# A change to a kernel

A Trainium2 kernel in raw Bass. Each change is traced through the code before it is run; then its result is given, and at the end why.

## The inputs

From the reference program:

~~~python
D_MODEL = 1024
BATCH = 1
SEQ = 256
DEPTH = 2
HEAD_DIM = 64
ROPE_DIM = HEAD_DIM // 4
ROPE_THETA = 500000.0
NORM_EPS = 1e-6
Q_BLOCK = 128
D_FF = 4 * D_MODEL
A_HEADS = 8
A_NOPE = HEAD_DIM - ROPE_DIM
A_KV_RANK = 256
IDX_HEADS = 8
IDX_DIM = 64
TOPK_MAX = 256
B_HEADS = 8
C_HEADS = 16
C_KV_GROUPS = 2
C_HPG = C_HEADS // C_KV_GROUPS
CMP_LEN = 32
CMP_STRIDE = 16
CMP_HIDDEN = 2 * HEAD_DIM
SEL_LEN = 64
SEL_N_MAX = 16
WINDOW = 512
N_BRANCH = 3
FORCE_SCORE = 1e4
AB_WIDTHS = (A_HEADS * HEAD_DIM, A_KV_RANK, ROPE_DIM, IDX_HEADS * IDX_DIM, IDX_DIM, IDX_HEADS,
             B_HEADS * HEAD_DIM, B_HEADS * HEAD_DIM, B_HEADS * HEAD_DIM, B_HEADS)
AB_IN = sum(AB_WIDTHS)
C_WIDTHS = (C_HEADS * HEAD_DIM,) + (C_KV_GROUPS * HEAD_DIM,) * 6 + (C_HEADS * N_BRANCH,)
C_IN = sum(C_WIDTHS)
MIX_WIDTH_AB = (A_HEADS + B_HEADS) * HEAD_DIM
MIX_WIDTH_C = C_HEADS * HEAD_DIM
N_EVEN = (DEPTH + 1) // 2
N_ODD = DEPTH // 2
DEPTH_2 = 1
N_MIXERS = 2
EXPAND = 2
EPS = 1e-6
def setup_inputs(seed=0):
    out = dict(first_inputs(seed))
    for name, value in second_inputs(seed + 1).items():
        if name != "x":
            out[name + "_2"] = value
    return out
def setup_inputs(seed=0):
    import zlib
    import numpy as np
    out = dict(_drawn_inputs(seed))
    spreads = {}
    factors = {'a_kv_norm': 8.0,
     'a_kidx_norm': 3.246,
     'c_b_gate': 4.165,
     'c_pe_k': 21.963,
     'c_pe_v': 8.0,
     'l0_norm_g_2': 3.899,
     'l0_q_norm_g_2': 8.0,
     'l0_k_norm_g_2': 8.0,
     'l0_lam_q1_2': 8.0,
     'l0_lam_k1_2': 8.0,
     'l0_lam_q2_2': 32.544,
     'l0_lam_k2_2': 26.04,
     'l0_head_norm_g_2': 23.799}
    for name, (base, spread) in spreads.items():
        noise = np.random.default_rng([zlib.crc32(name.encode()), seed]).standard_normal(out[name].shape)
        drawn = base * np.exp(spread * noise) if base else spread * noise
        out[name] = __import__('jax').numpy.asarray(drawn.astype(out[name].dtype))
    for name, factor in factors.items():
        out[name] = (out[name] * factor).astype(out[name].dtype)
    return out
~~~

## The kernel

This version passes the check below. Parts that the changes do not touch are left out, as marked.

~~~python
from contextlib import ExitStack
import numpy as np
import concourse.bass as bass
from concourse import mybir
F32 = mybir.dt.float32
F32R = mybir.dt.float32r
ALU = mybir.AluOpType
ACT = mybir.ActivationFunctionType
AX = mybir.AxisListType
P = 128
SEQ = 256
T = SEQ // P
# ... lines 13 to 43 left out
STEPS = 4
HPS = L_HEADS // STEPS
# ... lines 46 to 68 left out
UPS = 20
U_P = U_L + UPS - 4
UNITS = U_L + UPS * STEPS
TPP, PASSES = 10, 3
assert UPS % RAW == UPS % SPLIT == 0 and 2 * TPP == UPS and TPP * PASSES == FT - 2
# ... lines 74 to 77 left out
H_END = H_F + 4 * (STEPS - 1)
KEYS = P + SEQ
def l_unit(s):
    return U_L if s == 0 else U_P + UPS * (s - 1)
# ... lines 82 to 143 left out
    i, before = step
    return at(before * per + n, i, per)
def program(nc, x, stream, consts_d, cols_d, rows_d, sel_d, out):
    with ExitStack() as ctx:
# ... lines 148 to 234 left out
        l_squared, l_sums, l_rsqrt, l_normed = (sem(f"l_{n}") for n in ("squared", "sums", "rsqrt", "normed"))
# ... lines 236 to 333 left out
        def act_split(act, u, i=None):
            act.wait_ge(landed[u % RAW], at(16 * (u // RAW + 1), i, 16 * UPS // RAW))
            if u >= SPLIT:
                act.wait_ge(w_used, at(u - SPLIT + 1, i, UPS))
            nc.scalar.activation(wh[:, u % SPLIT, :], raw[:, u % RAW, :], ACT.Copy).then_inc(w_hi, 1)
        def dve_split(dve, u, i=None):
            dve.wait_ge(w_hi, at(u + 1, i, UPS))
# ... lines 341 to 380 left out
        def evac(eng, g, u_end, t, dst, scale, w, i=None, view=None):
            eng.wait_ge(w_used, at(u_end, i, UPS))
# ... lines 383 to 430 left out
        def z_out(z, n, dst, scale=None, bank=None):
            bank = pair[z % 2] if bank is None else bank
            d, s = dst.rearrange("p c s -> p (c s)"), bank[:, 0:n * SEQ]
            if z % 2 == 0:
                ins = nc.scalar.activation(d, s, ACT.Copy, scale=1.0 if scale is None else scale)
            elif scale is None:
                ins = nc.vector.tensor_copy(d, s)
            else:
                ins = nc.vector.tensor_scalar(d, s, scale, None, ALU.mult)
            ins.then_inc((z_act, z_dve)[z % 2], 1)
        def z_free(eng, z):
            if z >= 2:
                eng.wait_ge((z_act, z_dve)[z % 2], z // 2)
        fl = sml[:, 16:32].rearrange("p (t h) -> p t h", t=T)
        fe = sml[:, 32:48].rearrange("p (t h) -> p t h", t=T)
        lsg = sml[:, 48:64].rearrange("p (t h) -> p t h", t=T)
        wix = sml[:, 64:80].rearrange("p (t h) -> p t h", t=T)
        gate = sml[:, 96:192]
        gate_t = gate.rearrange("p (t b c) -> p t b c", t=T, b=3)
        vaf = va[:, :, :].rearrange("p t d -> p (t d)")
        xw = vaf[:, 0:2 * NJ * CG * N_CMP]
        xw_split = xhl[:, KD:KD + 4, :, :].rearrange("p c a s -> p (c a s)")
        xw_h = xw_split[:, 0:2 * NJ * CG * N_CMP]
        xw_l = xw_split[:, 2 * NJ * CG * N_CMP:4 * NJ * CG * N_CMP]
        pc = vaf[:, 0:T * C_HEADS * N_CMP]
        pct = vaf[0:HPG * N_CMP, 512:1024]
        vcb = ka[:, :, :, :].rearrange("p t h d -> p (t h d)")[0:HPG * N_CMP, 0:HPG * HD]
        kct = sml[:, 310:310 + CG * N_CMP]
        gx, gy = hr[0:CG * N_CMP, 0, :], hr[0:CG * N_CMP, 1, :]
        gk = sml[:, 450:480]
        gvr = hq[:, 0, 0:HPG * N_CMP]
        cmx = sml[:, 480:480 + T * C_HEADS]
        qss3, qrs3 = (sml[:, c:c + 32].rearrange("p (t h) -> p t h", t=T) for c in (208, 240))
        def spare(j):
            return (QK[:, 8 + 4 * j:12 + 4 * j, :].rearrange("p c s -> p (c s)")
                    .rearrange("p (t d) -> p t d", t=T))
        neg_lam, gain_col = sml[:, 303:304], col[:, G_HN:G_HN + 1]
        def o_ss(hd):
            return sml[:, 272 + 2 * hd:274 + 2 * hd]
        def o_eps(hd):
            return sml[:, 200 + 2 * hd:202 + 2 * hd]
        def o_rs(hd):
            return sml[:, 280 + 2 * hd:282 + 2 * hd]
        def tab(hd):
            return va[:, hd % 2, 0:KEYS]
        def prob(hd, a):
            return pr[:, a, :] if hd % 2 == 0 else o_tok[:, a, 512:512 + KEYS]
        def wt(hd):
# ... lines 479 to 494 stand in the diff
        STEPS_C = C_HEADS
        def c_keys(g):
            return QK[:, B_PAD + 2 * g:B_PAD + 2 * g + 2, :]
        FLOOR = -1e20
        def c_bank(st, t):
            return (pair, acc)[t][st % 2][:, 0:2 * (t + 1) * P]
        def c_pt(st, a):
            return (pt, pt2)[st % 2][:, a, :]
        def c_mix(st):
            return hr[:, st % 2, :].rearrange("p (a t d) -> p a t d", a=2, t=T)
        def c_stat(tile, st):
            return tile[:, 2 * st:2 * st + 2, :]
        WAKE = 12
        opening = (pair[0], pair[1], ptp, misc)
        @block.sync
        def _(sp):
            for t in range(T):
                nc.sync.dma_start(h[:, t, :], x[t]).then_inc(x_in, 16)
            def load(r, u):
                nc.sync.dma_start(raw[:, r, :], stream[u]).then_inc(landed[r], 16)
            for r in range(RAW):
                load(r, r)
            nc.sync.dma_start(cst[:, P:], consts_d[:, P:]).then_inc(c_in, 16)
            nc.sync.dma_start(sel_stage, sel_d).then_inc(sel_in, 16)
            nc.sync.dma_start(row[:, :], rows_d).then_inc(c_in, 16)
            with sp.Fori(0, UNITS // RAW - 1) as lap:
                for r in range(RAW):
                    sp.wait_ge(w_lo, lap * RAW + (r + 1))
                    load(r, lap * RAW + (r + RAW))
            for u in range(UNITS // RAW * RAW, UNITS):
                sp.wait_ge(w_lo, u - RAW + 1)
                load(u % RAW, u)
            for half in range(2):
                hs = slice(half * 512, (half + 1) * 512)
                for t in range(T):
                    sp.wait_ge(h_done, H_END - 3 + 2 * half + t)
                    nc.sync.dma_start(out[t][:, hs], h[:, t, hs]).then_inc(stored, 16)
            sp.wait_ge(stored, 2 * 16 * T)
        @block.tensor
        def _(pe):
            mm = nc.tensor.matmul
            def blocks(z0, blks, js, ready):
                for j in js:
                    ready(j)
                    z_free(pe, z0 + j)
                    pe_turn_z(pe, z0 + j, blks[2 * j:2 * j + 2])
            def keep_clock(bank, n):
                for _ in range(n):
# ... lines 543 to 553 left out
            def mlp(f0, u0, b, h0, next_b, next_h0):
                def up(f, u, i=None, blocks_k=range(KD)):
                    if blocks_k[0] == 0:
                        pe.wait_ge(w_lo, at(u + 1, i, UPS))
# ... lines 558 to 578 left out
                def down_ready(f, u, i=None):
                    pe.wait_ge(w_lo, at(u + 1, i, UPS))
# ... lines 581 to 919 left out
            mlp(FT, U_M1, 5, H_M0, 6, H_C)
            E0 = left(G_L)
            turns = {"weights": 0, "outputs": 0}
            def need(signal, n):
                if n > 0:
                    pe.wait_ge(signal, n)
            def ptp_free():
                need(l_w_out, turns["weights"])
                need(l_o_lo, turns["outputs"])
            def l_scores(s, hd):
                if hd == 0:
                    pe.wait_ge(z_act, z_count(s, 2))
                    pe.wait_ge(z_dve, z_count(s, 3))
                for a in range(2):
                    need(masked, 8 * s + 2 * hd + a - 1)
                    pe_scores(2 * hd + a, hd, 4 + hd, a)
            def l_turn_weights(s, hd):
                pe.wait_ge(l_weights, HPS * s + hd + 1)
                ptp_free()
                pe_turn_p(wt(hd)).then_inc(l_w_turned, 1)
                turns["weights"] += 1
            def l_mix(s, hd):
                pe.wait_ge(l_w_out, HPS * s + hd + 1)
                need(l_o_done, HPS * s + hd)
                if hd == 0:
                    pe.wait_ge(ev_act, E0 + 4 * s + 3)
                    pe.wait_ge(ev_dve, E0 + 4 * s + 3)
                v0 = 2 * GW + VDIM * hd
                pe_pv(misc, pt[:, hd % 2, :], lambda c: Y[:, c, v0:v0 + VDIM], VDIM).then_inc(l_pv_done, 1)
            def l_turn_output(s, hd):
                pe.wait_ge(l_o_done, HPS * s + hd + 1)
                if s < FAST:
                    ptp_free()
                elif hd > 0:
                    pe.wait_ge(masked, 8 * s + 8)
                    need(l_o_lo, HPS * s + (hd - 1 if hd == 3 else 0))
                for t in range(T):
                    last = nc.tensor.transpose(o_bank(s, hd)[:, t * P:(t + 1) * P],
                                               o_tok[:, t, hd * VDIM:(hd + 1) * VDIM], ident)
                last.then_inc(l_o_turned, 1)
                turns["outputs"] += s < FAST
            def l_turn_heads(s, j0):
                pe.wait_ge(l_normed, 2 * s + j0 // 2 + 1)
                if j0 == 0:
                    need(masked, 8 * s)
                else:
                    pe.wait_ge(z_act, z_count(s, 0))
                    pe.wait_ge(z_dve, z_count(s, 1))
# ... lines 968 to 982 stand in the diff
                    l_scores(FAST, (12, 14, 16, 17).index(u))
                if u == 14:
                    l_turn_weights(FAST, 0)
                if u == 15:
                    l_mix(FAST, 0)
                if u == 16:
                    l_turn_weights(FAST, 1)
                if u == 18:
                    l_mix(FAST, 1)
                    l_turn_output(FAST, 0)
                    l_turn_weights(FAST, 2)
            def behind(s, u):
# ... lines 995 to 1001 stand in the diff
                    attend_fast(u)
            def project(s):
                for j in range(4):
                    def free(j=j):
                        if j > 1:
                            pe.wait_ge(ev_act, E0 + 4 * s + j - 1)
                            pe.wait_ge(ev_dve, E0 + 4 * s + j - 1)
                        elif s == 1:
                            pe.wait_ge(ev_act, E0 + j + 3)
                            pe.wait_ge(ev_dve, E0 + j + 3)
                        elif s > 1:
                            pe.wait_ge(h_done, H_F + 4 * (s - 2) + 2 * j + 2)
                    pe_group(pe, j, l_unit(s) + 4 * j, 4, GW, free=free, block_b=6 if s == 0 and j == 0 else None,
                             after=lambda uu, j=j: behind(s, 4 * j + uu))
            def output(s):
                for half in range(2):
                    def free(half=half):
                        pe.wait_ge(ev_act, E0 + 4 * (s + 1) + half + 3)
                        pe.wait_ge(ev_dve, E0 + 4 * (s + 1) + half + 3)
                    pe_group(pe, half, l_unit(s + 1) + 16 + 2 * half, 2, GW, k0=o_block(s, 0), free=free,
                             ready=lambda uu: pe.wait_ge(l_o_lo, HPS * s + 2 * uu + 2), close=s + 1 < FAST,
                             after=lambda uu, half=half: behind(s + 1, 16 + 2 * half + uu))
            def last_output(hd, half):
                u = U_LAST + hd
                if half == 0:
                    pe.wait_ge(w_lo, u + 1)
                    pe.wait_ge(l_o_lo, HPS * FAST + hd + 1)
                k, ws = o_block(FAST, hd), slice(half * GW, (half + 1) * GW)
                for t in range(T):
                    ts = slice(t * P, (t + 1) * P)
                    last = mm3(acc[2 * half + t][:, :], xh[:, k, ts], xl[:, k, ts], wh[:, u % SPLIT, ws],
                               wl[:, u % SPLIT, ws], False, hd == HPS - 1)
                last.then_inc((l_half, w_used)[half], 1)
            project(0)
            for s in range(1, STEPS):
                project(s)
                output(s - 1)
            last_output(0, 0)
            l_mix(FAST, 2)
            l_turn_output(FAST, 1)
            last_output(0, 1)
            l_turn_weights(FAST, 3)
            last_output(1, 0)
            l_mix(FAST, 3)
            l_turn_output(FAST, 2)
            last_output(1, 1)
            last_output(2, 0)
            l_turn_output(FAST, 3)
# ... lines 1050 to 1053 left out
        def _(act):
# ... lines 1055 to 1090 left out
            def mlp(f0, u0, n, next_b, next_gain):
                def cross(f, u_end, i=None):
                    act.wait_ge(w_used, at(u_end, i, UPS))
# ... lines 1094 to 1097 left out
                def high(f, u_free, i=None):
                    act.wait_ge(sqr_done, at(f0 + f + 1, i, TPP))
                    act.wait_ge(w_used, at(u_free, i, UPS))
# ... lines 1101 to 1261 left out
                    evac(act, G_C + 3, U_CQ2 + 4, 0, Y[:, 0, CQ + GW:CQ + 2 * GW], rr(N_A1), GW)
                if it == 4:
                    act.wait_ge(z_turned, Z_C + 4)
                    z_out(Z_C + 3, 2, QK[:, 4:6, :], SCALE, acc[2])
                if it == 8:
                    act.wait_ge(dve_mid, 3)
                    s_.activation(pc[:, :], pc[:, :], ACT.Exp).then_inc(act_prep, 1)
                if it == 11:
                    for t in range(T):
                        act.wait_ge(pe_prep, 7 + t)
                        s_.activation(o_tok[:, t, 512:1024], acc[2 + t][:, :], ACT.Copy).then_inc(o_seeded, 1)
            output_and_turn(U_CO, 5, G_MLP1)
            mlp(FT, U_M1, N_M1, 6, G_L0)
            act.wait_ge(h_done, H_M1)
            act_sumsq(act, N_F, apart=True)
            for u in range(2):
                act_turn_block(act, 6, G_L0, (2 + u,))
                split(U_L + u + LEAD)
            for u in range(2, AHEAD):
                split(U_L + u + LEAD)
            E0 = left(G_L)
            def l_exponentials(s, hd):
                for a in range(2):
                    m = 2 * hd + a
                    act.wait_ge(negated, 8 * s + m + 1)
                    if HPS * s + hd >= 2:
                        act.wait_ge(l_weights, HPS * s + hd - 1)
                    for t, k0, nk in TK:
                        last = s_.activation(prob(hd, a)[:, k0:k0 + nk], sm[:, a, k0:k0 + nk], ACT.Exp,
                                             bias=nb[:, m, t:t + 1], scale=L_SCALE, accum_out=su[:, m, t:t + 1])
                    last.then_inc(exped, 1)
            def l_squares(s, hd):
                act.wait_ge(l_pv_done, HPS * s + hd + 1)
                for t in range(T):
                    o0 = t * VDIM
                    last = s_.activation(hr[:, hd % 2, o0:o0 + VDIM], misc[:, o0:o0 + VDIM], ACT.Square,
                                         accum_out=o_ss(hd)[:, t:t + 1])
                last.then_inc(l_o_squared, 1)
            def l_output_high(s, hd):
                act.wait_ge(l_o_turned, HPS * s + hd + 1)
                s_.activation(xh[:, o_block(s, hd), :], o_bank(s, hd), ACT.Copy, scale=gain_col).then_inc(l_o_hi, 1)
            def l_table_of(s, hd):
                if 2 * hd + 8 * s > 2:
                    act.wait_ge(masked, 8 * s + 2 * hd - 2)
                c = C_SLOPE + HPS * s + hd
                s_.activation(tab(hd), dist, ACT.Copy, scale=cst[:, c:c + 1]).then_inc(l_table, 1)
            def l_copy(s, hd):
                n = HPS * s + hd + 1
                act.wait_ge(l_w_turned, n)
# ... lines 1311 to 1328 stand in the diff
                if u == 16:
                    l_squares(FAST, 0)
                if u == 19:
                    l_output_high(FAST, 0)
                    l_squares(FAST, 1)
                if u in (9, 10, 14, 16):
                    l_table_of(FAST, (9, 10, 14, 16).index(u))
            def attend_fast_late(u):
                if u in (13, 15, 17, 18):
                    l_exponentials(FAST, (13, 15, 17, 18).index(u))
            def project(s, u):
                if u in (3, 7, 13, 15):
                    j = (3, 7, 13, 15).index(u)
                    if s > 0 and j == 2:
                        act.wait_ge(l_pv_done, HPS * s)
                    if s > 0 and j == 3:
                        act.wait_ge(l_o_done, HPS * s)
                    evac(act, j, l_unit(s) + 4 * j + 4, 0, Y[:, 0, j * GW:(j + 1) * GW], rr(N_L), GW)
                if u in (4, 8):
                    j = (4, 8).index(u)
# ... lines 1349 to 1356 stand in the diff
                    s_.activation(spare(2), Y[:, :, 3 * GW:4 * GW], ACT.Tanh, scale=0.5).then_inc(l_z_tanh, 1)
                for k, v in enumerate(z_turn_at(s)):
                    if u == v + 1:
                        j = 2 * k
# ... lines 1361 to 1366 stand in the diff
                    act.wait_ge(rstd_done, 6)
# ... lines 1368 to 1375 stand in the diff
                    if s == FAST:
                        attend_fast_late(u)
            split(UNITS - 1)
            l_copy(FAST, 3)
            l_squares(FAST, 2)
            l_output_high(FAST, 1)
            l_squares(FAST, 3)
            l_output_high(FAST, 2)
            l_output_high(FAST, 3)
        @block.gpsimd
        def _(pool):
            g = nc.gpsimd
            pc_ = Chain(pool, pool_c)
            g.memset(kid[:, :, :, :], 0.0)
            g.memset(decay[:].bitcast(F32), 0.0)
            g.memset(mhalf[:], -0.5)
            g.memset(mone[:], -1.0)
            g.memset(ones[:], 1.0)
            g.memset(eps[:, 0:1], EPS * HD)
            g.memset(eps[:, 1:2], EPS * VDIM)
            g.memset(zero[:].bitcast(F32), 0.0).then_inc(pool_const, 1)
            pool.wait_ge(pool_const, 1)
            def residual_rstd(n, count):
                pool.wait_ge(sq_done, count)
                pool_rsqrt(rr(n), ss(n), D, pc_.link).then_inc(rstd_done, 1)
            def mlp_rstd(n, count):
                pool.wait_ge(sq_done, count)
                pc_.link(pool_rsqrt(rr(n), ss(n), D, pc_.link))
                g.tensor_tensor(r2, rr(n), rr(n), ALU.mult).then_inc(rstd_done, 1)
            residual_rstd(N_A0, 1)
            pool.wait_ge(sel_in, 16)
            g.tensor_copy(selr[:, :, :].rearrange("p h q -> p (h q)"), sel_stage).then_inc(sel_set, 1)
            pool.wait_ge(c_in, 32)
            pool.wait_ge(ev_act, 1)
            pool.wait_ge(ev_dve, 1)
            tmp = hq[:, :, :].rearrange("p a s -> p (a s)")
            rope(g, pc_, Y[:, :, AKR:AKR + HD].unsqueeze(2), 1, tmp)
            for t in range(T):
                g.tensor_copy(ka[:, t, :, 0:ROPE], Y[:, t, AKR:AKR + ROPE].unsqueeze(1)
                              .broadcast_to([P, 8, ROPE])).then_inc(roped, 1)
            pool.wait_ge(a_stat, 1)
            pc_.link(pool_rsqrt(rr(S_CKV), ss(S_CKV), KV_RANK, pc_.link))
            pool_rsqrt(rr(S_KI), ss(S_KI), HD, pc_.link).then_inc(a_rstd, 1)
            pool.wait_ge(ev_act, left(G_QA))
            pool.wait_ge(ev_dve, left(G_QA))
            rope(g, pc_, heads_of(Y[:, :, AQI:AQI + 512], 8), 8, tmp, roped)
            pool.wait_ge(ev_act, left(G_KV))
            pool.wait_ge(ev_dve, left(G_KV))
# ... lines 1424 to 1445 left out
                                  v.unsqueeze(2).broadcast_to([P, CG, 2, HD])).then_inc(kv_doubled, 1)
            pool.wait_ge(dve_prep, 6)
            for it in range(STEPS_C + 3):
                if it == 1:
                    pool.wait_ge(ev_act, left(G_CO))
                    pool.wait_ge(ev_dve, left(G_CO))
                    rope(g, pc_, heads_of(Y[:, :, CQ + GW:CQ + 2 * GW], 8), 8, vaf[:, 512:1024], q_roped)
                if it < STEPS_C:
                    s_ = STEPS_AB + it
                    pc_.link(coefficients(s_))
                    g.tensor_tensor(c_stat(cf, s_), c_stat(rs, s_),
                                    gate_t[:, :, 1:3, it].rearrange("p t b -> p b t"), ALU.mult).then_inc(s_coef, 1)
                st = it - 3
                if st >= 0:
                    pool.wait_ge(s_scaled, STEPS_AB + st + 1)
                    if st == 8:
                        pool.wait_ge(o_seeded, 2)
                    tsum = hq[:, st % 2, 0:P].rearrange("p (t d) -> p t d", t=T)
                    pc_.link(g.tensor_tensor(tsum, c_mix(st)[:, 0], c_mix(st)[:, 1], ALU.add))
                    os = o_tok[:, :, st * HD:(st + 1) * HD]
                    g.tensor_tensor(os, os, tsum, ALU.add).then_inc(c_added, 1)
            mlp_rstd(N_M1, 4)
            pool.wait_ge(dve_prep, 14)
            g.tensor_tensor(fin2, row[:, R_FIN:R_FIN + D], row[:, R_FIN:R_FIN + D], ALU.mult).then_inc(fin_squared, 1)
            residual_rstd(N_F, 6)
            pc_.link(g.tensor_scalar(floor_l, ss(N_F), EPS / D, EPS * EPS, ALU.mult, ALU.add))
            pool.wait_ge(fin_summed, 2)
            pc_.link(g.tensor_scalar(rr(N_L), ss(N_L), 1.0 / D, 0.0, ALU.mult, ALU.add))
            pc_.link(g.tensor_tensor(rr(N_L), rr(N_L), floor_l, ALU.add))
            g.tensor_tensor(rr(N_L), rr(N_L), mhalf[:, 0:T], ALU.pow).then_inc(rstd_done, 1)
            pool.wait_ge(turned, 28)
            for t in range(T):
                g.tensor_tensor(h[:, t, :], h[:, t, :], row[:, R_FIN:R_FIN + D], ALU.mult).then_inc(h_done, 1)
            def norm(s, j):
                heads = slice(8 * j, 8 * j + 8)
                n = 4 * s + 2 * j
                pool.wait_ge(l_sums, 2 * s + j + 1)
                g.tensor_tensor(qrs3[:, :, heads], qss3[:, :, heads], eps[:, 0:1].unsqueeze(2).broadcast_to([P, T, 8]),
                                ALU.add).then_inc(l_rsqrt, 1)
                pool.wait_ge(l_rsqrt, n + 1)
                g.tensor_tensor(qrs3[:, :, heads], qrs3[:, :, heads], mhalf[:, 0:1].unsqueeze(2).broadcast_to([P, T, 8]),
                                ALU.pow).then_inc(l_rsqrt, 1)
            def rsqrt(s, hd):
                n = HPS * s + hd + 1
                pool.wait_ge(l_eps, n)
                pool.wait_ge(l_o_squared, n)
                g.tensor_tensor(o_rs(hd), o_ss(hd), o_eps(hd), ALU.add).then_inc(l_o_eps, 1)
                pool.wait_ge(l_o_eps, n)
# ... lines 1494 to 1507 stand in the diff
        def _(dve):
            v_ = nc.vector
            ch = Chain(dve, dve_c)
            def split(u, i=None):
                dve_split(dve, u, i)
            def group(g, u0, n, dst, scale, w, view=None, i=None):
                for uu in range(n):
                    split(u0 + uu + LEAD, i)
                evac(dve, g, u0 + n, 1, dst, scale, w, i, view)
            def residual_group(g, u0, n, half, i=None, ahead=True, scale=None):
                if ahead:
                    for uu in range(n):
                        split(u0 + uu + LEAD, i)
                dve.wait_ge(w_used, at(u0 + n, i, UPS))
                for t in range(T):
                    hs = h[:, t, half * 512:(half + 1) * 512]
                    if scale is None:
                        v_.tensor_tensor(hs, acc[2 * (g % 2) + t][:, :], hs, ALU.add).then_inc(h_done, 1)
                    else:
                        v_.scalar_tensor_tensor(out=hs, in0=hs, scalar=scale[:, t:t + 1], in1=acc[2 * (g % 2) + t][:, :],
                                                op0=ALU.mult, op1=ALU.add).then_inc(h_done, 1)
            def peaks(st):
                for t in range(T):
                    dve.wait_ge(s_scored, 2 * st + t + 1)
                    v_.tensor_reduce(c_stat(nb, st)[:, :, t], c_bank(st, t).rearrange("p (a k) -> p a k", a=2),
                                     AX.X, ALU.max, negate=True).then_inc(s_peaked, 1)
            def p_second(st):
                dve.wait_ge(s_turned, 2 * st + 2)
                if st >= 2:
                    dve.wait_ge(s_mixed, st - 1)
                v_.tensor_copy(c_pt(st, 1), ptp[:, 0:KEYS]).then_inc(s_copied, 1)
            def scaled(st, dst, coef):
                dve.wait_ge(s_mixed, st + 1)
                dve.wait_ge(s_coef, st + 1)
                v_.tensor_tensor(dst, misc[:, 0:2 * P].rearrange("p (a t d) -> p a t d", a=2, t=T),
                                 c_stat(coef, st).unsqueeze(3).broadcast_to([P, 2, T, HD]),
                                 ALU.mult).then_inc(s_scaled, 1)
            def output_and_turn(g, u0, b, gain, last_scaled):
                split(u0 + LEAD)
                last_scaled()
                for uu in (1, 2):
                    split(u0 + uu + LEAD)
                    dve_turn_block(dve, b - 1, ccs=(uu + 1,))
                split(u0 + 3 + LEAD)
                residual_group(g, u0, 4, 0, ahead=False)
                for uu in range(4, 8):
                    split(u0 + uu + LEAD)
                    if uu in (5, 6):
# ... lines 1556 to 1902 left out
                dve.wait_ge(l_table, HPS * s + hd + 1)
                bias = tab(hd)
                for a in range(2):
                    m = 2 * hd + a
                    n = 8 * s + m + 1
                    dve.wait_ge(scored, n)
                    if n > 2:
                        dve.wait_ge(exped, n - 2)
                    for t, k0, nk in TK:
                        last = v_.tensor_tensor_reduce(sm[:, a, k0:k0 + nk], pair[a][:, k0:k0 + nk],
                                                       bias[:, k0:k0 + nk], 1.0, -3.4e38, ALU.add, ALU.max,
                                                       mx[:, m, t:t + 1])
                    last.then_inc(masked, 1)
                    dve.wait_ge(masked, n)
                    v_.tensor_scalar(nb[:, m, :], mx[:, m, :], -L_SCALE, None, ALU.mult).then_inc(negated, 1)
            def l_combine(s, hd):
                n, m = HPS * s + hd + 1, 2 * hd
                dve.wait_ge(exped, 2 * n)
                v_.reciprocal(rs[:, m + 1, :], su[:, m + 1, :]).then_inc(l_recip, 1)
                v_.scalar_tensor_tensor(out=o_eps(hd), in0=su[:, m, :], scalar=EPS * VDIM, in1=su[:, m, :],
                                        op0=ALU.mult, op1=ALU.mult).then_inc(l_eps, 1)
                dve.wait_ge(l_recip, n)
                v_.scalar_tensor_tensor(out=cf[:, m, :], in0=rs[:, m + 1, :], scalar=neg_lam, in1=su[:, m, :],
                                        op0=ALU.mult, op1=ALU.mult).then_inc(l_coef, 1)
                dve.wait_ge(l_coef, n)
                for t, k0, nk in TK:
                    ks = slice(k0, k0 + nk)
                    last = v_.scalar_tensor_tensor(out=wt(hd)[:, ks], in0=prob(hd, 1)[:, ks],
                                                   scalar=cf[:, m, t:t + 1], in1=prob(hd, 0)[:, ks],
                                                   op0=ALU.mult, op1=ALU.add)
                last.then_inc(l_weights, 1)
            def l_gated(s, hd):
                dve.wait_ge(l_z_silu, s + 1)
                dve.wait_ge(l_o_rsqrt, HPS * s + hd + 1)
                for t in range(T):
                    o0 = t * VDIM
                    last = v_.scalar_tensor_tensor(
                        out=o_tok[:, t, hd * VDIM:(hd + 1) * VDIM], in0=misc[:, o0:o0 + VDIM],
                        scalar=o_rs(hd)[:, t:t + 1], in1=zs[:, t, hd * VDIM:(hd + 1) * VDIM],
                        op0=ALU.mult, op1=ALU.mult)
                last.then_inc(l_o_done, 1)
            def l_output_low(s, hd):
                dve.wait_ge(l_o_hi, HPS * s + hd + 1)
                k = o_block(s, hd)
                v_.scalar_tensor_tensor(out=xl[:, k, :], in0=o_bank(s, hd), scalar=gain_col,
                                        in1=xh[:, k, :].bitcast(F32), op0=ALU.mult, op1=ALU.subtract).then_inc(l_o_lo, 1)
            def l_normalise(s, j):
                dve.wait_ge(l_rsqrt, 4 * s + 2 * j + 2)
# ... lines 1951 to 1969 stand in the diff
                    l_peaks(FAST, (13, 15, 17, 18).index(u))
                if u == 18:
                    l_gated(FAST, 0)
                if u == 19:
                    dve.wait_ge(l_o_squared, HPS * FAST + 2)
                    l_output_low(FAST, 0)
            def attend_fast_late(u):
                if u in (14, 16, 18, 19):
                    l_combine(FAST, (14, 16, 18, 19).index(u))
            def project(s, u):
                if u in (3, 7, 13, 15):
                    j = (3, 7, 13, 15).index(u)
                    if s > 0 and j == 2:
                        dve.wait_ge(l_pv_done, HPS * s)
# ... lines 1984 to 1996 stand in the diff
                        dve.wait_ge(z_turned, Z_L + 4 * s + j + 1)
                        z_out(Z_L + 4 * s + j, 2, QK[:, 2 * j:2 * j + 2, :], col[:, (GQ, GK)[k]:(GQ, GK)[k] + 1])
                if u == (17 if s > 0 else 15):
                    dve.wait_ge(l_z_tanh, s + 1)
                    v_.scalar_tensor_tensor(out=zs, in0=spare(2), scalar=1.0, in1=zs, op0=ALU.add,
                                            op1=ALU.mult).then_inc(l_z_silu, 1)
                if 0 < s < FAST and u in (17, 19):
                    if s == 1:
                        dve.wait_ge(h_done, H_F)
# ... lines 2006 to 2011 stand in the diff
                    dve.wait_ge(rstd_done, 6)
# ... lines 2013 to 2023 stand in the diff
            l_gated(FAST, 1)
            split(UNITS - 1)
            l_output_low(FAST, 1)
            l_gated(FAST, 2)
            l_output_low(FAST, 2)
            l_gated(FAST, 3)
            l_output_low(FAST, 3)
            for half in range(2):
                if half == 0:
                    dve.wait_ge(l_half, HPS)
                else:
                    dve.wait_ge(w_used, UNITS)
                for t in range(T):
                    hs = h[:, t, half * 512:(half + 1) * 512]
                    v_.tensor_tensor(hs, acc[2 * half + t][:, :], hs, ALU.add).then_inc(h_done, 1)
def unit_stream(ab_w_in, a_w_uk, a_w_uv, ab_w_out, mlp_w1, mlp_w2, c_w_in, ck1, cv1, c_w_out, l_in, l_out):
    def columns(w, c0, c1):
        g = np.zeros((w.shape[0], GW), np.float32)
        g[:, :c1 - c0] = w[:, c0:c1]
        return g.reshape(-1, 2, P, GW).transpose(0, 2, 1, 3).reshape(-1, P, UW)
    def projection(w):
        n = w.shape[1]
        return [columns(w, c, min(c + GW, n)) for c in range(0, n, GW)]
    def by_pair(w):
        return w.reshape((CG, HPG) + w.shape[1:]).swapaxes(0, 1)
    def mlp(w1, w2):
        up = w1.reshape(KD, P, FT, P).transpose(2, 1, 0, 3).reshape(FT, 1, P, UW)
        down = w2.reshape(FT, 1, P, UW)
        out = [up[0], up[1]]
        for f in range(FT - 2):
            out += [up[f + 2], down[f]]
        return out + [down[FT - 2], down[FT - 1]]
    def compress(w):
        return [w.reshape(2, NJ // 2, P, P).transpose(0, 2, 1, 3).reshape(2, P, UW)]
    cut = np.split(ab_w_in, np.cumsum(AB_W)[:-1].tolist(), axis=1)
    parts = projection(np.concatenate([cut[k] for k in AB_ORDER[:5]], axis=1))
    parts += projection(cut[AB_ORDER[5]]) + projection(cut[AB_ORDER[6]]) + projection(a_w_uk) + projection(a_w_uv)
    parts += sum([projection(cut[k]) for k in AB_ORDER[7:]], []) + projection(np.roll(ab_w_out, B_HEADS * HD, axis=0))
    parts += mlp(mlp_w1[0], mlp_w2[0])
    q, kc, vc, ks, vs, kw, vw, gl = np.split(c_w_in, np.cumsum((1024, 128, 128, 128, 128, 128, 128)).tolist(), axis=1)
    q = by_pair(q.reshape(D, C_HEADS, HD).swapaxes(0, 1)).reshape(C_HEADS, D, HD).swapaxes(0, 1).reshape(D, -1)
    gl = by_pair(gl.reshape(D, C_HEADS, 3).swapaxes(0, 1)).reshape(C_HEADS, D, 3).transpose(1, 2, 0).reshape(D, -1)
    parts += projection(np.concatenate([kc, vc, gl], axis=1)) + projection(q[:, :GW])
    parts += compress(ck1) + compress(cv1) + projection(np.concatenate([ks, kw, vs, vw], axis=1)) + projection(q[:, GW:])
    parts += projection(by_pair(c_w_out.reshape(C_HEADS, HD, D)).reshape(-1, D))
    parts += mlp(mlp_w1[1], mlp_w2[1])
    for s in range(STEPS + 1):
        if s < STEPS:
            parts += [columns(l_in, j * BRANCH + s * GW, j * BRANCH + (s + 1) * GW) for j in range(4)]
        if 0 < s < STEPS:
            parts += projection(l_out[(s - 1) * GW:s * GW])
    parts += [l_out[(STEPS - 1) * GW:].reshape(HPS, P, UW)]
# ... lines 2076 to 2104 left out
~~~

## The check

Each version is built for the chip and then run in the instruction-level simulator with its race detector on. The run must end, and the outputs must be finite and agree with the reference within bounds. A version can fail by a data race, a semaphore race, a deadlock, NaN or inf, wrong values, a read of memory that it has not written, or a refusal by the build. The simulator fills memory that was never written with NaN and refuses most reads of bytes that still belong to an earlier tile.

## Change 1, to the kernel above

~~~diff
--- before.py
+++ after.py
@@ -479,16 +479,17 @@
             return (work, abias)[hd % 2]
         FAST = STEPS - 1
         AHEAD = 4
-        SCORE_AT, MIX_AT = (0, 2, 5, 7), (6, 8, 11, 13)
+        SCORE_AT, MIX_AT, O_TURN_AT = (12, 15, 18, 21), (18, 21, 24, 27), (21, 24, 27, 30)
+        def length(s):
+            return UPS - 4 if s == 0 else UPS
         def z_turn_at(s):
-            return (9, 11) if s == FAST else (10, 13)
+            return (9, 11)
         def z_count(s, j):
             return (Z_L + 4 * s + j) // 2 + 1
         def o_block(s, hd):
             return KD + 4 * (s % 2) + hd
         def o_bank(s, hd):
             return ptp[:, 0:SEQ] if s < FAST else (misc[:, SEQ:], pair[0][:, 0:SEQ], pair[1][:, 0:SEQ], pair[0][:, 0:SEQ])[hd]
-        O_TURN_AT = (9, 11, 13, 15)
         block = ctx.enter_context(nc.Block())
         STEPS_AB = A_HEADS // 2 + B_HEADS // 2
         FOX = B_HEADS // 2
@@ -968,15 +969,15 @@
                 for j in (j0, j0 + 1):
                     src = (j // 2) * GW + (j % 2) * 2 * P
                     pe_turn_z(pe, Z_L + 4 * s + j, [tiles_of(Y, src), tiles_of(Y, src + P)])
-            def attend(s, u):
+            def attend(s, p):
                 for hd in range(HPS):
-                    if u == SCORE_AT[hd]:
+                    if p == SCORE_AT[hd]:
                         l_scores(s, hd)
-                    if u == MIX_AT[hd] - 1:
+                    if p == MIX_AT[hd] - 1:
                         l_turn_weights(s, hd)
-                    if u == MIX_AT[hd]:
+                    if p == MIX_AT[hd]:
                         l_mix(s, hd)
-                    if u == O_TURN_AT[hd]:
+                    if p == O_TURN_AT[hd]:
                         l_turn_output(s, hd)
             def attend_fast(u):
                 if u in (12, 14, 16, 17):
@@ -995,7 +996,9 @@
                 if s == 0:
                     turn_rest(6, H_C, u)
                 if s > 0:
-                    attend(s - 1, u)
+                    attend(s - 1, u + length(s - 1))
+                if s < FAST:
+                    attend(s, u)
                 if u in z_turn_at(s):
                     l_turn_heads(s, 2 * z_turn_at(s).index(u))
                 if s == FAST:
@@ -1311,18 +1314,18 @@
                 if n > 2:
                     act.wait_ge(l_pv_done, n - 2)
                 s_.activation(pt[:, hd % 2, :], ptp[:, 0:KEYS], ACT.Copy).then_inc(l_w_out, 1)
-            def attend(s, u):
+            def attend(s, p):
                 for hd in range(HPS):
-                    if u == MIX_AT[hd]:
+                    if p == MIX_AT[hd]:
                         l_copy(s, hd)
-                    if u == SCORE_AT[hd] + 2:
+                    if p == SCORE_AT[hd] + 2:
                         l_exponentials(s, hd)
-                    if u == MIX_AT[hd] + 1:
+                    if p == MIX_AT[hd] + 1:
                         l_squares(s, hd)
-                    if u == O_TURN_AT[hd] + 1:
+                    if p == O_TURN_AT[hd] + 1:
                         l_output_high(s, hd)
-                if u in (3, 5):
-                    l_table_of(s, 2 + (u == 5))
+                if p in (8, 9, 15, 18):
+                    l_table_of(s, (8, 9, 15, 18).index(p))
             def attend_fast(u):
                 if u in (15, 17, 19):
                     l_copy(FAST, (15, 17, 19).index(u))
@@ -1349,8 +1352,6 @@
                     act.wait_ge(ev_act, E0 + 4 * s + j + 1)
                     act.wait_ge(ev_dve, E0 + 4 * s + j + 1)
                     s_.activation(spare(j), Y[:, :, j * GW:(j + 1) * GW], ACT.Square).then_inc(l_squared, 1)
-                if s < FAST and u in (12, 14):
-                    l_table_of(s, u // 2 - 6)
                 if u == (16 if s > 0 else 15):
                     act.wait_ge(ev_act, E0 + 4 * s + 4)
                     act.wait_ge(ev_dve, E0 + 4 * s + 4)
@@ -1361,6 +1362,7 @@
                         act.wait_ge(z_turned, Z_L + 4 * s + j + 1)
                         z_out(Z_L + 4 * s + j, 2, QK[:, 2 * j:2 * j + 2, :], col[:, (GQ, GK)[k]:(GQ, GK)[k] + 1])
             for u in range(16):
+                attend(0, u)
                 if u >= AHEAD:
                     split(U_L + u + LEAD)
                 if u == 3:
@@ -1368,8 +1370,10 @@
                 project(0, u)
             for s in range(1, STEPS):
                 for u in range(UPS):
-                    attend(s - 1, u)
-                    if s == FAST:
+                    attend(s - 1, u + length(s - 1))
+                    if s < FAST:
+                        attend(s, u)
+                    else:
                         attend_fast(u)
                     split(l_unit(s) + u + LEAD)
                     project(s, u)
@@ -1494,14 +1498,18 @@
                 g.tensor_tensor(o_rs(hd), o_rs(hd), mhalf[:, 0:2], ALU.pow).then_inc(l_o_rsqrt, 1)
             norm(0, 0)
             norm(0, 1)
-            for s in range(1, STEPS):
-                p = s - 1
-                norm(s, 0)
-                rsqrt(p, 0)
-                rsqrt(p, 1)
-                norm(s, 1)
-                rsqrt(p, 2)
-                rsqrt(p, 3)
+            rsqrt(0, 0)
+            norm(1, 0)
+            rsqrt(0, 1)
+            norm(1, 1)
+            rsqrt(0, 2)
+            rsqrt(0, 3)
+            for s in range(1, FAST):
+                for hd in range(3):
+                    rsqrt(s, hd)
+                norm(s + 1, 0)
+                rsqrt(s, 3)
+                norm(s + 1, 1)
             for hd in range(HPS):
                 rsqrt(FAST, hd)
         @block.vector
@@ -1951,19 +1959,19 @@
                 v = heads_of(Y[:, :, j * GW:(j + 1) * GW], 8)
                 v_.tensor_tensor(v, v, qrs3[:, :, 8 * j:8 * j + 8].unsqueeze(3).broadcast_to([P, T, 8, HD]),
                                  ALU.mult).then_inc(l_normed, 1)
-            def attend(s, u):
+            def attend(s, p):
                 for hd in range(HPS):
-                    if u == O_TURN_AT[hd] + 1:
+                    if p == O_TURN_AT[hd] + 1:
                         l_output_low(s, hd)
                 for hd in range(HPS):
-                    if u == SCORE_AT[hd] + 1:
+                    if p == SCORE_AT[hd] + 1:
                         l_peaks(s, hd)
                 for hd in range(HPS):
-                    if u == SCORE_AT[hd] + 3:
+                    if p == SCORE_AT[hd] + 3:
                         l_combine(s, hd)
-            def attend_late(s, u):
+            def attend_late(s, p):
                 for hd in range(HPS):
-                    if u == MIX_AT[hd] + 1:
+                    if p == MIX_AT[hd] + 1:
                         l_gated(s, hd)
             def attend_fast(u):
                 if u in (13, 15, 17, 18):
@@ -1984,13 +1992,13 @@
                     if s > 0 and j == 3:
                         dve.wait_ge(l_o_done, HPS * s)
                     evac(dve, j, l_unit(s) + 4 * j + 4, 1, Y[:, 1, j * GW:(j + 1) * GW], rr(N_L), GW)
-                if u in (5, 9):
-                    j = (5, 9).index(u)
+                if u in (5, 8):
+                    j = (5, 8).index(u)
                     dve.wait_ge(l_squared, 2 * s + j + 1)
                     v_.tensor_reduce(qss3[:, :, 8 * j:8 * j + 8], spare(j).rearrange("p t (h d) -> p t h d", d=HD),
                                      AX.X, ALU.add).then_inc(l_sums, 1)
-                if u in (7, 11):
-                    l_normalise(s, u // 4 - 1)
+                if u in (7, 10):
+                    l_normalise(s, u // 3 - 2)
                 for k, v in enumerate(z_turn_at(s)):
                     if u == v + 1:
                         j = 2 * k + 1
@@ -2006,6 +2014,7 @@
                     residual_group((u - 17) // 2, l_unit(s) + u - 1, 2, (u - 17) // 2, ahead=False,
                                    scale=rr(N_F) if s == 1 else None)
             for u in range(16):
+                attend(0, u)
                 if u >= AHEAD:
                     split(U_L + u + LEAD)
                 if u == 3:
@@ -2013,11 +2022,15 @@
                 project(0, u)
             for s in range(1, STEPS):
                 for u in range(UPS):
-                    attend(s - 1, u)
-                    if s == FAST:
+                    attend(s - 1, u + length(s - 1))
+                    if s < FAST:
+                        attend(s, u)
+                    else:
                         attend_fast(u)
                     split(l_unit(s) + u + LEAD)
-                    attend_late(s - 1, u)
+                    attend_late(s - 1, u + length(s - 1))
+                    if s < FAST:
+                        attend_late(s, u)
                     project(s, u)
                     if s == FAST:
                         attend_fast_late(u)
~~~

### Trace

1. Hunks in order.
   - Placement: `SCORE_AT` (12,15,18,21), `MIX_AT` (18,21,24,27) and `O_TURN_AT` (21,24,27,30) now count positions p from the step's own start. `length` is 16 for step 0, else 20. `z_turn_at` is (9,11) everywhere.
   - PE: `attend(s-1, u+length(s-1))`, then `attend(s, u)` for s<FAST. Touches pair, ptp, misc, QK, pt.
   - ACT: same positions, tables at p 8, 9, 15, 18 (va), the old calls at 12 and 14 removed, loops call two attends.
   - Pool: new order of `norm` and `rsqrt`.
   - DVE: `attend` and `attend_late` by p, reduce at 5 and 8, normalise at 7 and 10, loops call two attends.

2. Does each position run exactly once? Step 0 covers p=0..15, and step 1 with +16 covers 16..35. Step 1 covers 0..19, and step 2 covers 20..39. The last position used is 31. Step 2's attention ends in step 3 at u=11, and `attend_fast` handles FAST. `(8,9,15,18).index(p)` issues four tables per step. `u//3-2` gives 0 at 7 and 1 at 10. Counts are complete.

3. Do the turned heads arrive for `l_scores(s,0)` at PE u=12? ACT squares j=1 at u=8 after the evacuations at 7. DVE's reduce at u=8 waits `l_squared, 2*s+j+1`. Pool's norm follows, then DVE normalises at 10, and PE turns at 11 waiting `l_normed` 2s+2. That turn also waits for z_out 0 and 1, issued at ACT and DVE u=10 after PE's turn at 9. z_out 2 and 3 are issued at u=12. PE's scores at u=12 wait for both z counts. Nothing on ACT or DVE up to that z_out needs a score of the same step, so no cycle arises.

4. Pool order against its inputs. For step 0, the squares fall at step 1 u=3, 6, 9, 12 and the sums of step 1 at 5 and 8. Merged: r0(3), n0(5), r1(6), n1(8), r2(9), r3(12), exactly the printed order. For s=1 the squares fall at 19, then u=2, 5, 8 of step 2. DVE's u=5 runs `attend_late` (gated 2) before the reduce, and Pool has rsqrt(1,2) before norm(2,0). At u=8 gated(1,3) precedes the reduce, and Pool has rsqrt(1,3) before norm(2,1). Step 2 into 3 is the same. The order matches, with no deadlock here.

5. ptp sharing. For p=20, turn weights 1 needs `l_w_out` 1, from the copy at 18. For p=21, turn output 0 needs `l_o_done` 1 (gated at 19) and `l_w_out` 2. The ACT copy at p=21 waits only for the turn at 20. For p=23, weights 2 needs one `l_o_lo`, from DVE at 22 behind ACT at 22. For p=24, output 1 needs the copy at 24. For p=26, weights 3 needs `l_o_lo` 2 from p=25. For p=27 and 30 the pattern repeats. At the overlap, turn_output(0,3) is at step 1 u=14 and weights(1,0) at u=17 needs `l_o_lo` 4, given at u=15. The Python counters in `turns` follow PE issue order, so the waits are right.

6. pair banks. Scores m need `masked` m-1, so the earlier use of pair[a] is read out. p=15 needs head 0's mask (13), p=18 needs head 1's (16), p=21 needs head 2's (19). Step 1's head turn at u=9 waits `masked, 8*s`=8, given at u=6; step 2's mask 16 comes at u=2. QK is overwritten only after `z_turned`, which PE issues behind step s-1's last scores (u=5 or u=1).

7. Is wt(hd) safe? `l_combine` has no wait on `l_w_turned`. combine(2) writes work at p=21 while PE turned wt(0) at p=17. combine waits `exped, 2*n`. ACT issues exponentials(2) at p=20 after copy(0) at p=18, which begins with `act.wait_ge(l_w_turned, n)`. exponentials(3) at 23 follow copy(1) at 21. Across steps, exponentials(s+1,0) at u=14 follow copy(s,2) at u=8 or 4, and exponentials(s+1,1) at 17 follow copy(s,3) at u=11 or 7. For FAST, exponentials at 13 and 15 follow copies at 4 and 7. The transitive edge survives in every case.

8. Tables. tab(0) for s=1 at u=8 waits masked 6 (step 1 u=3). tab(1) at 9 waits masked 8 (u=6). Table 2 at 15 waits head 0's mask at 13, and table 3 at 18 waits head 1's mask at 16. Peaks at 13, 16, 19, 22 find their tables already issued. FAST's tables at 9 and 10 wait 22 and 24, given by u=2. In step 0 the first write of va moves from u=12 to u=8. A hidden scratch use for `fin_summed` would be finished, since `rstd_done` 6 is waited for at u=3. Some earlier users of va are in the left-out lines.

9. V and z in Y. mix(0,3) is at step 1 u=11, and evac j=2 at u=13 waits `l_pv_done, HPS*s`=4. Later steps mix until u=7. gated(0,3) is at u=12 and evac j=3 at u=15 waits `l_o_done` 4. gated(1,0) at u=19 comes after silu at u=17. mix(s,0) waits for evacuation 3 of its own step, at u=13, so fresh V is read.

10. Small statistics. o_eps(hd) for step 1 is written from p=15, while gated(0,3), which waits for Pool's `l_o_rsqrt`, is at u=12. o_ss(0) is rewritten only after `l_pv_done` 5, and PE's mix waited `l_o_done` 4. su and prob are guarded by `l_weights` (exponentials(1,0) need 3), sm and nb by `exped, n-2`. The columns of qss3, qrs3, o_ss, o_rs and o_eps do not overlap.

11. pt and misc. The copy waits `l_pv_done, n-2`, and mix waits `l_o_done` for the head before. The Trainium skill's PSUM page makes any two engines on one bank and quadrant a collision. Squares (ACT) precede gated (DVE) through Pool's rsqrt, and output_high precedes output_low through `l_o_hi`. Both pairs are ordered.

12. Output projection inside step 1. Unit 16 needs `l_o_lo` 2 and unit 17 needs 4, given at DVE u=15. DVE's residual at u=17 waits for unit 17. PE's u=17 hook needs `l_weights` 5 from DVE u=15. At u=19 DVE first needs `scored` 14 (PE 18) and gated(1,0) needs ACT's squares (PE 18). Then the residual waits for unit 19, which PE reaches without them. Step 2's `free` waits for those residuals, and no earlier DVE item needs step 2. xh blocks alternate by s%2: step 2's first write, at step 3 u=2, follows output(0) by a full step through `l_o_turned`.

13. Earlier first writes in step 0: sm at 13, pr at 14, work at 15. work's write waits on ACT's exponentials, so both DVE and ACT are past their opening uses; other aliases are in left-out lines.

14. Weighing: the merged orders on all engines agree and the guards count cumulatively per step. The riskiest new access is DVE's rewrite of wt(hd) without its own wait, closed by `act.wait_ge(l_w_turned, n)` ahead of the exponentials. The forecast is a pass, with residual doubt about the hidden aliases of va and work in step 0.

Verdict before the run: it passes the check (chance of passing: 86 in 100).

### Result

The version passed the check.

## Why change 1 passed

A near version deadlocked:

~~~text
DeadlockException: Deadlock detected!
simulate(): machine quiescent with 21 timeline(s) still parked — deadlock:
  core 0 I-3225: parked on SemWait { wait: SyncWait { sync_type: semaphore, id: 202, ant_name: Some("l_o_done"), wait_mode: sem_ge_imm, wait_value: Some(1), wait_reg: None }, receive_overhead_ns: 12 }
  core 0 I-5607: parked on SemWait { wait: SyncWait { sync_type: semaphore, id: 120, ant_name: Some("ev_dve"), wait_mode: sem_ge_imm, wait_value: Some(17), wait_reg: None }, receive_overhead_ns: 8 }
[cut]
~~~

From that version to this one:

~~~diff
--- before.py
+++ after.py
@@ -1499,12 +1499,16 @@
             norm(0, 0)
             norm(0, 1)
-            for s in range(1, STEPS):
-                p = s - 1
-                norm(s, 0)
-                rsqrt(p, 0)
-                rsqrt(p, 1)
-                norm(s, 1)
-                rsqrt(p, 2)
-                rsqrt(p, 3)
+            rsqrt(0, 0)
+            norm(1, 0)
+            rsqrt(0, 1)
+            norm(1, 1)
+            rsqrt(0, 2)
+            rsqrt(0, 3)
+            for s in range(1, FAST):
+                for hd in range(3):
+                    rsqrt(s, hd)
+                norm(s + 1, 0)
+                rsqrt(s, 3)
+                norm(s + 1, 1)
             for hd in range(HPS):
                 rsqrt(FAST, hd)
~~~

The risk was Pool's single in-order stream meeting DVE's. After the change DVE reaches `l_gated(0, 0)` at p=19, which is u=3 of step 1. It waits there for `l_o_rsqrt` 1. DVE's reduce that raises `l_sums` to 3 comes later, at u=5. Pool must therefore issue `rsqrt(0, 0)` before `norm(1, 0)`, and the new lines do.

The near version kept `norm(s, 0)` ahead of `rsqrt(p, 0)`. Pool then waits for `l_sums` 3, DVE waits for `l_o_rsqrt` 1 before it can produce it, and `l_o_done` stays at 0. The message shows a wait on `l_o_done` 1. It is likely PE's `l_turn_output(0, 0)` at p=21, since the message names no engine. The wait on `ev_dve` 17 is likely a follower of the stalled DVE.

The remaining order agrees too. Step 0's squares fall at u=3, 6, 9, 12 against sums at 5 and 8. Later steps have squares at 19, then 2, 5, 8, and `l_gated` runs in `attend_late` before `project`. Hence three `rsqrt`, `norm(s + 1, 0)`, `rsqrt(s, 3)`, `norm(s + 1, 1)`. The rule comes from the code: one engine's stream blocks at its first unmet wait. The message confirms the stall.

On a chip. No chip run of this version is shown, and a pass in the simulator leaves that open.

The trace in hindsight. The forecast was right. Step 4 decided it: it merged squares and sums into r0(3), n0(5), r1(6), n1(8), r2(9), r3(12), and noted that gated 2 and gated 3 precede the reduces at u=5 and u=8 in later steps. Recounted, these hold. Steps 8 and 13 rested on left-out lines for earlier uses of `va`, `work` and other aliases; the pass settles those doubts for the simulator only. Step 4 did not spell out what the old Pool order would do, which is the stall the near version shows.

To carry over. When a change moves work to other positions of a software pipeline, merge the order in which each in-order engine's waits become satisfiable, and check that a helper engine's hand-written sequence (here Pool's `norm` and `rsqrt`) follows it in the first, middle and last steps.
